# A change to a kernel

A Trainium2 kernel in Tile. Each change is traced through the code before it is run; then its result is given, and at the end why.

## The inputs

From the reference program:

~~~python
D_MODEL = 1024
BATCH = 1
SEQ = 512
DEPTH = 1
A_HEADS = 8
A_HEAD_DIM = 64
A_WIDTH = A_HEADS * A_HEAD_DIM
DILATED_PATTERNS = ((128, 1), (512, 4), (2048, 16))
BAND_BLOCK = 128
REL_BUCKETS = 32
REL_MAX_DIST = 2048
M_HEADS = 8
M_NOPE = 64
M_ROPE = 32
M_V = 64
M_Q_LORA = 768
M_KV_LORA = 256
M_WIDTH = M_HEADS * M_V
ROPE_THETA = 10000.0
Q_BLOCK = 128
D_FF = -(-8 * D_MODEL // (3 * 256)) * 256
N_MOD = 6
EPS = 1e-6
NEG_INF = -1e30
IN_SIZES = (3 * A_WIDTH, M_Q_LORA, M_KV_LORA, M_ROPE, D_MODEL, D_MODEL)
IN_WIDTH = 3 * A_WIDTH + M_Q_LORA + M_KV_LORA + M_ROPE + 2 * D_MODEL
IN_SPLIT_POINTS = (3 * A_WIDTH,
                   3 * A_WIDTH + M_Q_LORA,
                   3 * A_WIDTH + M_Q_LORA + M_KV_LORA,
                   3 * A_WIDTH + M_Q_LORA + M_KV_LORA + M_ROPE,
                   3 * A_WIDTH + M_Q_LORA + M_KV_LORA + M_ROPE + D_MODEL)
DEPTH_2 = 2
GRID_W = 64
CTX_LEN = 256
MIX_WIDTH = D_MODEL
FOURIER_WIDTH = MIX_WIDTH // 4
F_OFF = 0
def setup_inputs(seed=0):
    out = dict(first_inputs(seed))
    for name, value in second_inputs(seed + 1).items():
        if name != "x":
            out[name + "_2"] = value
    return out
def setup_inputs(seed=0):
    import zlib
    import numpy as np
    out = dict(_drawn_inputs(seed))
    spreads = {}
    factors = {'rel_bias': 3.728,
     'b_ada': 2.903,
     'g_mix': 8.0,
     'g_q_lora': 8.0,
     'g_kv_lora': 8.0,
     'g_ffn': 3.269,
     'ctx_2': 4.459,
     'norm1_g_2': 8.0,
     'norm2_g_2': 6.864,
     'q_norm_g_2': 8.0,
     'k_norm_g_2': 8.0}
    for name, (base, spread) in spreads.items():
        noise = np.random.default_rng([zlib.crc32(name.encode()), seed]).standard_normal(out[name].shape)
        drawn = base * np.exp(spread * noise) if base else spread * noise
        out[name] = __import__('jax').numpy.asarray(drawn.astype(out[name].dtype))
    for name, factor in factors.items():
        out[name] = (out[name] * factor).astype(out[name].dtype)
    return out
~~~

## The kernel

This version passes the check below. Parts that the changes do not touch are left out, as marked.

~~~python
import contextlib
import itertools
import math
import numpy as np
import concourse.bass as bass
import concourse.tile as tile
from concourse import bacc as _bacc
from concourse import mybir
from concourse._compat import with_exitstack
from concourse.bass_utils import run_bass_kernel_spmd
F32 = mybir.dt.float32
F32R = mybir.dt.float32r
# ... lines 13 to 17 left out
P = 128
T = 512
TC = 256
D = 1024
KD = D // P
EPS = 1e-6
NEG = -1e30
NE = 16
TWO_PI = 2.0 * math.pi
# ... lines 27 to 30 left out
def _two_pi_parts():
    parts, rest = [], TWO_PI
    for _ in range(3):
# ... lines 34 to 39 left out
def _constants():
    f4 = np.float32
    eye = np.eye(P, dtype=f4)
# ... lines 43 to 79 left out
    mult = ((dist >= 0) & (dist <= 128)).astype(int) + ((dist >= 0) & (dist % 4 == 0)) + ((dist >= 0) & (dist % 16 == 0))
# ... lines 81 to 101 left out
    inv = (f4(10000.0) ** (-np.arange(0, 64, 2, dtype=f4) / f4(64))).astype(f4)
    row, col = (t // 64).astype(f4), (t % 64).astype(f4)
    ax = np.zeros((2, P, T))
    for p in range(P):
        ang = (row if p < 64 else col) * inv[p % 32]
        ax[0, p] = np.cos(ang)
        ax[1, p] = np.sin(ang) * (-1.0 if p % 64 < 32 else 1.0)
# ... lines 109 to 118 left out
class Kern:
    def __init__(self, ctx, tc, a):
        self.ctx, self.tc, self.nc, self.a = ctx, tc, tc.nc, a
# ... lines 122 to 136 left out
    def nm(self, s):
        self.n += 1
        return f"{s}_{self.n}"
# ... lines 140 to 144 left out
    def u(self, dt=F32, pool=None):
        return (pool or self.up).tile([P, 512], dt, tag="u", name=self.nm("u"))
# ... lines 147 to 160 left out
            t = self.tmp.tile([P, T], F32, tag="tmp", name=self.nm("t"))
# ... lines 162 to 168 left out
    def mmp(self, tag="mm", shape=(P, 512)):
        return self.ps.tile(list(shape), F32, tag=tag, name=self.nm(tag))
    def copy(self, out, in_):
        self.flip ^= 1
        if self.flip:
            self.nc.scalar.copy(out, in_)
        else:
            self.nc.vector.tensor_copy(out, in_)
    def load_w(self, src, kt, cols):
        t = self.wp.tile([P, 2048], F32, tag="W", name=self.nm("W"))
# ... lines 179 to 182 left out
        wh, wl = self.sp.tile([P, 2048], F32R, tag="S", name=self.nm("wh")).rearrange("p (s k c) -> s p k c", s=2, c=P)
        for to, of, n in pieces:
# ... lines 185 to 199 left out
    def mm3(self, ps, wh, wl, x, kt, k0=0):
# ... lines 201 to 207 left out
    def split(self, ps, n, scale=None, pool=None):
# ... lines 209 to 217 left out
    def square_into(self, accs, t, i, n, scale=1.0, parts=1, alone=False):
        nc = self.nc
        if alone:
            accs.append(self.scratch(n))
            nc.scalar.activation(accs[-1], t, AF.Square, scale=scale)
        elif i < parts:
            if len(accs) <= i:
                accs.append(self.unit(n)[:, :n])
            nc.scalar.activation(accs[i], t, AF.Square, scale=scale)
        else:
            sq = self.scratch(n)
            nc.scalar.activation(sq, t, AF.Square, scale=scale)
            eng = nc.gpsimd if i % parts else nc.vector
            eng.tensor_tensor(accs[i % parts], accs[i % parts], sq, ALU.add)
    def sums(self, accs, n, ps=None):
        nc = self.nc
        if ps is None:
            ps = self.mmp("aux")[:, : n // P]
        for t in range(n // P):
            for i, acc in enumerate(accs):
                nc.tensor.matmul(ps[:, t : t + 1], acc[:, t * P : t * P + P], self.ones[:, 0:1], start=i == 0, stop=i == len(accs) - 1)
        return ps
# ... lines 240 to 247 left out
        for _ in range(3):
# ... lines 249 to 252 left out
    def rstd(self, ps, width, keep=False):
        w = ps.shape[1]
        ms = self.sm(16)[:, :w]
        out = self.const([P, w], name="inv") if keep else self.sm(16)[:, :w]
        self.nc.vector.tensor_scalar(ms, ps, 1.0 / width, EPS, ALU.mult, ALU.add)
        return self.rsqrt(ms, out)
    def spread(self, cols, n, out=None, tag="aux"):
        nc = self.nc
        ps = self.mmp(tag)[:, :n]
        for t in range(0, n // P, 2):
            dg = self.small.tile([P, 2, P], F32, tag="diag", name=self.nm("diag"), bufs=2)
            c, e = cols[:, t : t + 2], self.eye
            c = bass.AP(tensor=c.tensor, offset=c.offset, ap=[list(x) for x in c.ap] + [[0, P]])
            e = bass.AP(tensor=e.tensor, offset=e.offset, ap=[list(e.ap[0]), [0, 2], list(e.ap[1])])
            self.last = nc.vector.tensor_tensor(dg, e, c, ALU.mult).ins
            nc.tensor.matmul(ps[:, t * P : t * P + TC], self.ones, dg, start=True, stop=True)
        if out is None:
            out = self.unit(n)[:, :n]
        nc.scalar.copy(out, ps)
        return out
    def modulated(self, x, n, g, b, inv, pool=None, out=None):
# ... lines 274 to 297 left out
        ps = self.mmp("aux")
# ... lines 299 to 306 left out
        self.eye, self.flipm, self.swap, self.selr, self.cd, self.sd = (c[:, i * P : (i + 1) * P] for i in range(6))
# ... lines 308 to 310 left out
        self.ones = self.const([P, P], name="ones")
# ... lines 312 to 329 left out
        ps, qn, kn = self.transposed_rows([rows(a["pool_scale_2"]), rows(a["q_norm_g_2"]), rows(a["k_norm_g_2"])])
# ... lines 331 to 333 left out
    def gemv(self, w, vs, bias, mod, secs, wide=False):
        nc = self.nc
        for s in secs:
            if wide:
                accs = [self.ap.tile([P, D], F32, tag="acc", name=self.nm("acc")) for _ in range(2)]
            else:
                accs = [self.u()]
            for i in range(4):
                wt = self.wp.tile([P, 2, D], F32, tag="W", name=self.nm("G"))
# ... lines 343 to 348 left out
        ps = self.mmp("aux")
# ... lines 350 to 380 left out
        ps = self.mmp("aux")
# ... lines 382 to 395 left out
        for _ in range(n):
# ... lines 397 to 403 left out
        for _ in range(n):
# ... lines 405 to 433 left out
        ps = self.mmp()
# ... lines 435 to 448 left out
            t = self.wp.tile([P, 2048], F32, tag="W", name=self.nm("X"))
# ... lines 450 to 460 left out
        self.xT = [big[k // 4][:, k % 4, :] for k in range(KD)]
        return self.load_T(self.a["x"][0], T, self.xT)
    def load_ctx(self):
        t = self.cx.tile([P, KD, TC], F32, tag="ctx", name="ctxT")
# ... lines 465 to 468 left out
        pr = self.pp.tile([P, 512], F32, tag="P", name=self.nm("P"))[:, :n]
# ... lines 470 to 491 left out
    def block1(self):
# ... lines 493 to 501 left out
        ps = self.mmp("O")
# ... lines 503 to 515 left out
        accs = []
# ... lines 517 to 521 left out
        inv = self.spread(self.rstd(self.sums(accs, T, self.mmp("S")[:, :4]), D), T, tag="S")
# ... lines 523 to 527 left out
        mod = lambda s: self.mod1[:, 8 * s : 8 * s + 8]
# ... lines 529 to 544 left out
            t = self.wp.tile([P, 2048], F32, tag="W", name=self.nm("rev")).rearrange("p (h c) -> p h c", c=512)
# ... lines 546 to 607 left out
        zero = self.tmp.tile([P, T], F32, tag="tmp", name=self.nm("zero"))
# ... lines 609 to 614 left out
        st = {}
# ... lines 616 to 634 left out
        ps = self.mmp()
        self.mm3(ps, wh, wl, h, KD)
        pr = self.tmp.tile([P, 512], F32, tag="tmp", name=self.nm("pr"))
        nc.vector.tensor_tensor(pr, ps, ek, ALU.mult)
        ps = self.mmp()
        nc.tensor.matmul(ps, self.selr, pr, start=True, stop=True)
# ... lines 641 to 721 left out
        def to_x(m, ps, q=slice(0, T)):
# ... lines 723 to 734 left out
        first = [self.load_w(w[:, 0:256], KD, 256) for w in (wg, wu)]
        h = [[self.u(F32R) for _ in range(KD)] for _ in range(2)]
        for q, inv in zip(HALVES, invs):
# ... lines 738 to 750 left out
        def after(q):
# ... lines 752 to 754 left out
            ms, inv = self.sm(16)[:, :4], self.const([P, 4], name="inv")
# ... lines 756 to 761 left out
        for nt in (8, 8, 6):
# ... lines 763 to 773 left out
                    t = self.tmp.tile([P, 512], F32, tag="tmp", name=self.nm("sg"))
# ... lines 775 to 802 left out
            if f0 == 8 * P:
                C = Stream("c", TC, 1, 32, self.cT)
                accs = []
# ... lines 806 to 812 left out
        self.nc.scalar.activation(qg, ps, AF.Identity, scale=gain)
# ... lines 814 to 818 left out
        t = self.tmp.tile([P, T], F32, tag="tmp", name=self.nm("t"))[:, :n]
# ... lines 820 to 824 left out
        sq = self.tmp.tile([P, T], F32, tag="tmp", name=self.nm("sq"))[:, :n]
# ... lines 826 to 841 left out
            tab = self.wp.tile([P, 2048], F32, tag="W", name=self.nm("dft"))
# ... lines 843 to 854 left out
    def pool_diffs(self, st, i):
# ... lines 856 to 865 left out
        add = lambda o, x, lo, hi, d0, d1: nc.gpsimd.tensor_tensor(o[:, lo:hi], x[:, lo + d0 : hi + d0], x[:, lo + d1 : hi + d1], ALU.add)
# ... lines 867 to 892 left out
            pr = self.pp.tile([P, 768], F32, tag="P", name=self.nm("P"))[:, :nk]
# ... lines 894 to 912 left out
    def ctx_norm(self, layer, C):
        mod = lambda s: self.mod2[layer][:, 1, 8 * s : 8 * s + 8]
        C.h = self.modulated(C.xT, TC, self.gain(self.n1[layer], mod(1)), mod(0), self.spread(C.inv, TC), pool=self.yp)
    def front(self, layer, streams, last):
        nc, a = self.nc, self.a
        X, C = streams
        X.fine = C.fine = not last
        mod = lambda st, s: self.mod2[layer][:, st.v, 8 * s : 8 * s + 8]
        X.pool, C.pool = self.up, self.yp
        w_in = a["w_in_2"][layer]
        order = (2, 3, 4, 5, 1, 0) if last else (4, 5, 2, 3, 1, 0)
        ahead = self.first if last else self.ahead(w_in[:, 256 * order[0] :], KD)
# ... lines 925 to 928 left out
        nc.gpsimd.dma_start(wf, a["w_fourier_2"][layer].rearrange("(k p) c -> p k c", p=P))
        wpool = self.tmp.tile([P, 2, P], F32, tag="wpool", name=self.nm("wpool"), bufs=1)
        nc.gpsimd.memset(wpool, 0.0)
        for g in range(4):
            r = 64 * (g % 2)
            nc.gpsimd.dma_start(wpool[r : r + 64, g // 2, r : r + 64], a["w_pool_2"][layer, g])
        if layer == 0:
            gain = self.gain(self.n1[layer], mod(X, 1))
            g = self.const([P, 8], name="gain")
            nc.vector.tensor_tensor(g, gain, self.g_fin, ALU.mult)
            X.h = [[self.u(F32R) for _ in range(KD)] for _ in range(2)]
            for q, inv in zip(HALVES, self.inv12):
                self.modulated(part(X.xT, q), TC, g, mod(X, 0), self.spread(inv, TC), out=[part(t, q) for t in X.h])
            fin = self.u()
            for q, inv in zip(HALVES, self.inv1):
                self.spread(inv, TC, fin[:, q])
        kt = [self.kv.tile([P, 768], F32, tag="K", name=self.nm("K")) for _ in range(2)]
        vt = [self.kv.tile([P, 6, P], F32, tag="V", name=self.nm("V")) for _ in range(2)]
        act = [X] if last else [X, C]
        for st in streams:
            st.q, st.f, st.p, st.mix = [], [], [], [None] * 8
            st.ms, st.sc, st.nsc = self.sm(16), self.sm(16), self.sm(16)
        def project(i, st, ps):
            n = st.n
            nt = n // P
            k0 = 0 if st is X else T
            if 8 <= i < 10:
                sq, qg = self.head_square(ps, n), self.gained(ps, n, self.kn[layer])
                yield
                inv = self.rstd(self.sums([sq], n), P)
                kg = self.turned(qg, n) if st is X else qg
                yield
                row = self.spread(inv, n, self.tmp.tile([P, T], F32, tag="tmp", name=self.nm("row"))[:, :n])
                nc.vector.tensor_tensor(kt[i - 8][:, k0 : k0 + n], kg, row, ALU.mult)
            elif i >= 10:
                t = self.tmp.tile([P, T], F32, tag="tmp", name=self.nm("v"))[:, :n]
                self.copy(t, ps)
                yield
                tp = self.mmp("T")
                for j in range(nt):
                    nc.tensor.transpose(tp[:, j * P : j * P + P], t[:, j * P : j * P + P], self.eye)
                self.copy(vt[i - 10][:, k0 // P : (k0 + n) // P, :], tp[:, :n].rearrange("p (j q) -> p j q", q=P))
            elif i >= 4:
                hd = i - 4
                sq, qg = self.head_square(ps, n), self.gained(ps, n, self.qn[layer])
                yield
                ms = st.ms[:, hd * nt : hd * nt + nt]
                nc.vector.tensor_scalar(ms, self.sums([sq], n), 1.0 / P, EPS, ALU.mult, ALU.add)
                st.q.append(self.turned(qg, n) if st is X else qg)
                if hd == 3:
                    w = 4 * nt
                    self.rsqrt(st.ms[:, :w], st.sc[:, :w])
                    nc.vector.tensor_scalar(st.sc[:, :w], st.sc[:, :w], P**-0.5, None, ALU.mult)
                    nc.vector.tensor_scalar(st.nsc[:, :w], st.sc[:, :w], -1.0, None, ALU.mult)
            else:
                t = self.unit(n)[:, :n]
                self.copy(t, ps)
# ... lines 986 to 994 left out
        for c in order:
            first = c == order[0]
            if c == 4 and last:
                self.ctx_norm(layer, C)
            raw = None if first else self.load_w(w_in[:, c * 256 : c * 256 + 256], KD, 256)
            todo = [(o, st) for o in (0, 1) for st in (C, X) if st in act or c >= 4]
            sets = ahead if first else [None] * 2
            if c == order[0] == 4:
                todo = [(0, C), (1, C), (0, X), (1, X)]
            for o, st in todo:
                sets[o] = sets[o] or self.split_w(raw, KD, [(0, o * P, P)])
                if first and st is X:
# ... lines 1007 to 1012 left out
                else:
                    ps = self.mmp("S" if st is C else "mm", (P, 1024) if st is C else (P, 512))[:, : st.n]
# ... lines 1015 to 1019 left out
            if c == 2:
                for k in range(2):
# ... lines 1022 to 1024 left out
                    self.copy(af[:, k, :], ps)
            if c == 5 and layer == 0:
                for k in range(KD):
                    nc.vector.scalar_tensor_tensor(X.xT[k], X.xT[k], self.g_fin[:, k : k + 1], fin, ALU.mult, ALU.mult)
                self.dbg("x2", self.xT[0])
        while late:
            advance()
        def behind():
            if not last:
                for hd in range(4):
                    yield from self.attend(C, hd, kt[hd // 2], vt[hd // 2], T, TC)
            for st in act[::-1]:
                yield from self.fourier(st, st.f, af)
            for st in act[::-1]:
                yield from self.pooled(st, wpool, self.pscale[layer])
        bg = behind()
        for hd in range(4):
            for _ in self.attend(X, hd, kt[hd // 2], vt[hd // 2], 0, 768):
                next(bg, 0)
                next(bg, 0)
        for _ in bg:
            pass
        for st in act:
            self.router(layer, st)
        for st in act:
            st.mixs = ([m[0][:, : st.n] for m in st.mix], [m[1][:, : st.n] for m in st.mix])
            st.accs = []
            def to_x(m, ps, st=st):
                nc.vector.scalar_tensor_tensor(st.xT[m], ps, mod(st, 2)[:, m : m + 1], st.xT[m], ALU.mult, ALU.add)
                self.square_into(st.accs, st.xT[m], m, st.n, alone=m == 7)
                if st is C and m % 2:
                    next(toks, 0)
            self.lo = nc.vector if st is X else nc.gpsimd
            self.dense(a["w_out_2"][layer], KD, st.mixs, st.n, to_x)
            self.lo = nc.vector
            self.dbg(st.name + f"a{layer}", st.xT[0])
            if st is C:
                for _ in toks:
                    pass
                self.fetch(X, 0)
            self.route(layer, st, st is act[-1])
            if st is C:
                list(self.gather(X, True))
            elif not last:
                toks = self.tokens(st)
        if last:
# ... lines 1071 to 1073 left out
    def router(self, layer, st):
        nc, a = self.nc, self.a
        mod = lambda s: self.mod2[layer][:, st.v, 8 * s : 8 * s + 8]
        st.g, st.b = self.gain(self.n2[layer], mod(4)), mod(3)
        tw = lambda: self.unit(TC)[:, 0:TC].rearrange("p (k e) -> p k e", e=32)
        wide = lambda t: bass.AP(tensor=t.tensor, offset=t.offset, ap=[list(x) for x in t.ap] + [[0, NE]])
        wr, gw = tw(), tw()
        nc.gpsimd.dma_start(wr[:, :, 0:NE], a["w_router_2"][layer].rearrange("(k p) e -> p k e", p=P))
        nc.gpsimd.memset(gw, 0.0)
        nc.gpsimd.tensor_tensor(gw[:, :, 0:NE], wr[:, :, 0:NE], wide(st.g), ALU.mult)
        nc.gpsimd.tensor_tensor(wr[:, :, 0:NE], wr[:, :, 0:NE], wide(st.b), ALU.mult)
        ps = self.mmp("aux")
        for k in range(KD):
            nc.tensor.matmul(ps[:, 0:NE], self.ones, wr[:, k, 0:NE], start=k == 0, stop=k == KD - 1)
        bw = self.const([P, NE], name="bw")
        nc.vector.tensor_copy(bw, ps[:, 0:NE])
        gb, rows = self.const([P, 2, 8], name="gb"), self.unit(TC)
        nc.vector.tensor_copy(gb[:, 0, :], st.g)
        nc.vector.tensor_copy(gb[:, 1, :], st.b)
        ps = self.mmp("aux")
        for h in range(2):
            nc.tensor.transpose(ps[0:8, h * P : h * P + P], gb.rearrange("p v (i h) -> p (v i) h", h=2)[:, :, h], self.eye)
        nc.vector.tensor_copy(rows[0:8, 0:TC], ps[0:8, 0:TC])
        st.gb = self.const([P, 2, 8], name="gb")
        ps = self.mmp("aux")
        for j in range(2):
            nc.tensor.transpose(ps[:, 8 * j : 8 * j + 8], rows[0:8, j:TC:2], self.eye[0:8, 0:8])
        nc.vector.tensor_copy(st.gb.rearrange("p v (i j) -> p j v i", j=2), ps[:, 0:16].rearrange("p (j v i) -> p j v i", j=2, v=2))
        st.router = gw, bw
    def route(self, layer, st, toks):
# ... lines 1104 to 1106 left out
        mod = lambda s: self.mod2[layer][:, st.v, 8 * s : 8 * s + 8]
        gw, bw = st.router
        lg = self.mmp("T")[:, :n]
        for k in range(KD):
            q = k % 4
            nc.tensor.matmul(lg[32 * q : 32 * q + 32, :], gw[:, k, :], st.xT[k], start=k < 4, stop=k >= 4)
        wide = lambda t: bass.AP(tensor=t.tensor, offset=t.offset, ap=[list(x) for x in t.ap] + [[0, NE]])
        lq = self.tmp.tile([P, T], F32, tag="tmp", name=self.nm("lq"))[:, :n]
        (nc.vector.tensor_copy if st.cap == 32 else nc.scalar.copy)(lq, lg)
        st.inv = inv = self.rstd(self.sums(st.accs, n), D)
        ps = self.mmp("aux")
        for t in range(nt):
            nc.tensor.matmul(ps[:, t * NE : t * NE + NE], lq[:, t * P : t * P + P], self.sel16, start=True, stop=True)
        aff = self.rp.tile([P, 4, NE], F32, tag="aff" + st.name, name=self.nm("aff"), bufs=1)[:, :nt, :]
        for t in range(nt):
            nc.vector.scalar_tensor_tensor(aff[:, t, :], ps[:, t * NE : t * NE + NE], inv[:, t : t + 1], bw, ALU.mult, ALU.add)
# ... lines 1123 to 1126 left out
        nc.vector.tensor_reduce(sm, aff, AX.X, ALU.add)
        nc.vector.reciprocal(sm, sm)
        nc.vector.tensor_tensor(aff, aff, wide(sm), ALU.mult)
        per = P // st.cap
        st.affx = self.rp.tile([P, 4, NE // per, per + 1], F32, tag="affx" + st.name, name=self.nm("affx"), bufs=1)[:, :nt]
        tp = self.mmp("aux")
        for t in range(nt):
            nc.tensor.transpose(tp[0:NE, t * P : t * P + P], aff[:, t, :], self.eye)
        work, mask = self.unit(n)[0:NE, :n], self.unit(n)[0:NE, :n]
        for r in range(st.cap // 8):
            m8, src = self.sm(8), work if r else tp[0:NE, :n]
            nc.vector.max(m8[0:NE, :], src)
            nc.vector.match_replace(work, m8[0:NE, :], src, -1.0)
            if r == 0:
                for t in range(nt):
                    nc.gpsimd.tensor_copy(st.affx[:, t, :, 0:per], aff[:, t, :].rearrange("p (g j) -> p g j", j=per))
                    tk = self.tok[:, t : t + 1]
                    nc.gpsimd.tensor_copy(st.affx[:, t, :, per], bass.AP(tensor=tk.tensor, offset=tk.offset, ap=[list(tk.ap[0]), [0, NE // per]]))
            if r == 0 and toks:
                for _ in self.tokens(st):
                    pass
        nc.vector.tensor_scalar(mask, work, 0.0, None, ALU.is_lt)
        nc.vector.tensor_tensor_scan(work, mask, mask, 0.0, ALU.add, ALU.bypass)
        nc.vector.tensor_tensor(work, work, mask, ALU.mult)
        tp = self.mmp("aux")
        for t in range(nt):
            nc.tensor.transpose(tp[:, t * NE : t * NE + NE], work[:, t * P : t * P + P], self.eye[0:NE, 0:NE])
        st.slot = self.rp.tile([P, 4, NE], F32, tag="slot" + st.name, name=self.nm("slot"), bufs=1)[:, :nt, :]
        nc.vector.tensor_copy(st.slot, tp[:, : nt * NE].rearrange("p (t e) -> p t e", e=NE))
    def tokens(self, st):
        nc, inv = self.nc, st.inv
        st.hh, st.hl = [], []
        for t in range(st.n // P):
            tp = self.mmp("S", (P, 1024))
            for k in range(KD):
                nc.tensor.transpose(tp[:, k * P : k * P + P], st.xT[k][:, t * P : t * P + P], self.eye)
            if st.fine:
                for c in range(2):
                    o = self.u()
                    nc.scalar.activation(o, tp[:, 512 * c : 512 * c + 512], AF.Copy, scale=inv[:, t : t + 1])
# ... lines 1167 to 1169 left out
            hh, hl = ([self.u(F32R, st.pool) for _ in range(2)] for _ in range(2))
            for c in range(2):
                src = tp[:, 512 * c : 512 * c + 512]
                full = self.tmp.tile([P, T], F32, tag="tmp", name=self.nm("full"))
                nc.scalar.activation(hh[c], src, AF.Copy, scale=inv[:, t : t + 1])
                nc.scalar.activation(full, src, AF.Copy, scale=inv[:, t : t + 1])
# ... lines 1176 to 1179 left out
    def chosen(self, st, e0):
        nc = self.nc
        nt, cap = st.n // P, st.cap
        w = st.span * cap
        oh = [self.unit(2 * w, F32R)[:, : 2 * w].rearrange("p (t c) -> p t c", c=w) for _ in range(nt // 2)]
        st.oh = [oh[t // 2][:, t % 2, :] for t in range(nt)]
        for t in range(nt):
            s = st.slot[:, t, e0 : e0 + st.span]
            s = bass.AP(tensor=s.tensor, offset=s.offset, ap=[list(x) for x in s.ap] + [[0, cap]])
            io = self.iota[:, :cap]
            io = bass.AP(tensor=io.tensor, offset=io.offset, ap=[list(io.ap[0]), [0, st.span], list(io.ap[1])])
            nc.vector.tensor_tensor(st.oh[t].rearrange("p (e s) -> p e s", s=cap), s, io, ALU.is_equal)
    def picks(self, st, e0):
        nc = self.nc
        nt, cap = st.n // P, st.cap
        w, per = st.span * cap, P // cap
        st.next = [], [], [], []
        for g in range(w // P):
            ps = self.mmp("aux")[:, : per + 1]
            for t in range(nt):
                nc.tensor.matmul(ps, st.oh[t][:, g * P : g * P + P].bitcast(F32), st.affx[:, t, e0 // per + g, :], start=t == 0, stop=t == nt - 1)
            gt, ix = (self.rp.tile([P, 1], F32, tag=x + st.name, name=self.nm(x), bufs=2 * w // P) for x in ("gt", "ix"))
            it = self.rp.tile([P, 1], I32, tag="it" + st.name, name=self.nm("it"), bufs=2 * w // P)
            nc.vector.tensor_copy(it, ps[:, per : per + 1])
            nc.vector.tensor_copy(ix, ps[:, per : per + 1])
            for j in range(per):
                r = slice(j * cap, j * cap + cap)
                nc.vector.tensor_copy(gt[r, :], ps[r, j : j + 1])
                if st.fine:
                    g1 = self.rp.tile([P, 1], F32, tag="g1" + st.name, name=self.nm("g1"), bufs=2 * st.span)
                    i1 = self.rp.tile([P, 1], I32, tag="i1" + st.name, name=self.nm("i1"), bufs=2 * st.span)
                    nc.vector.tensor_copy(g1[0:cap, :], ps[r, j : j + 1])
                    nc.vector.tensor_copy(i1[0:cap, :], ps[r, per : per + 1])
                    st.next[3].append((g1[0:cap, :], i1[0:cap, :]))
            for o, x in zip(st.next, (gt, ix, it)):
                o.append(x)
    def fetch(self, st, e0):
# ... lines 1217 to 1219 left out
        st.rows = [t[:, D * g : D * g + D] for g in range(2)]
        for r, it in zip(st.rows, st.next[2]):
            self.nc.gpsimd.indirect_dma_start(r, None, self.a["tokens_" + st.name], bass.IndirectOffsetOnAxis(it, 0))
    def gather(self, st, act=False):
        nc = self.nc
        nt, w = st.n // P, st.span * st.cap
        st.xe = []
        for k in range(KD):
            ps = self.mmp()[:, :w]
            i = 0
            for g, r in enumerate(st.rows if st.fine else ()):
                c = 256 * (k // 2) + k % 2
                nc.tensor.transpose(ps[:, g * P : g * P + P], r[:, c : c + 255 : 2], self.eye)
            for t in range(0 if st.fine else nt):
                for src in (st.hh, st.hl):
                    c = 256 * (k % 4 // 2) + k % 2
                    nc.tensor.matmul(ps, src[t][k // 4][:, c : c + 255 : 2], st.oh[t], start=i == 0, stop=i == 2 * nt - 1)
                    i += 1
            if k * w % T == 0:
                row = self.u()
            x = row[:, k * w % T : k * w % T + w]
            if act or k % 2:
                nc.scalar.activation(x, ps, AF.Identity, scale=st.gb[:, 0, k : k + 1], bias=st.gb[:, 1, k : k + 1])
            else:
# ... lines 1244 to 1256 stand in the diff
                sc = self.unit(st.n, F32R)
                self.nc.vector.tensor_scalar(sc, self.row[:, : st.n], ix, None, ALU.is_equal)
            scs.append(sc)
        st.out = (scs, st.here[0])
    def load_e(self, src, i):
        pool, tag, bufs = self.places[self.turn % len(self.places)]
        self.turn += 1
# ... lines 1264 to 1276 stand in the diff
    def experts(self, layer, streams):
        nc, a = self.nc, self.a
        mod = lambda st, s, layer=layer: self.mod2[layer][:, st.v, 8 * s : 8 * s + 8]
        later = []
        self.row = self.u()
        nc.gpsimd.dma_start(self.row, a["token"])
        ws = [a[w][layer] for w in ("w_gate_2", "w_up_2", "w_down_2")]
        for e in range(NE):
            for st in streams:
                if e % st.span == 0:
                    if st.fine:
                        st.here = st.next
                    if e or st is not streams[-1]:
                        st.cur = st.xe
                if st.cap == 64 and e % 4 == 1 and e + 3 < NE:
                    if st.fine:
                        self.fetch(st, e + 3)
                    else:
                        self.chosen(st, e + 3)
# ... lines 1296 to 1304 stand in the diff
                    if not st.fine:
                        continue
                    if e == NE - P // st.cap and wi == 1:
                        back = self.summed(st, mod(st, 5))
# ... lines 1309 to 1318 stand in the diff
                wts = {}
                for i, st in steps:
                    if i not in wts:
                        wts[i] = self.load_e(ws[wi][e], i)
                    for j in range(2):
                        k = 2 * i + j
                        if wi < 2:
                            if wi == 0 and st is streams[-1] and next(ready, 0) is None:
                                st.cur = st.xe
                            lhs = st.cur[k][:, e % st.span * st.cap : (e % st.span + 1) * st.cap]
                            if st.fine:
# ... lines 1330 to 1343 stand in the diff
                        list(self.gather(st))
                    if wi == 0:
                        st.hid = self.xp.tile([P, w], F32, tag="hid" + st.name, name=self.nm("hid"), bufs=2)
                        nc.scalar.activation(st.hid, st.ps, AF.Silu)
                    elif wi == 1:
                        nc.vector.tensor_tensor(st.hid, st.ps, st.hid, ALU.mult)
                        tp = self.mmp()
                        for i in range(w // P):
                            c = 256 * (i // 2) + i % 2
                            nc.tensor.transpose(tp[:, i * P : i * P + P], st.hid[:, c : c + 255 : 2], self.eye)
                        ht = self.xp.tile([P, w], F32, tag="ht" + st.name, name=self.nm("ht"), bufs=2)
                        self.copy(ht, tp[:, :w])
                        if st.fine:
                            v = ht.rearrange("p (g b q t) -> p b q g t", b=2, q=4, t=32)
                            st.lhs = [v[:, k % 2, k // 2] for k in range(KD)]
                        else:
                            nw = w // P
                            st.lhs = [ht[:, P * (k % nw) + st.cap * (k // nw) : P * (k % nw) + st.cap * (k // nw) + st.cap] for k in range(KD)]
                    else:
                        per = P // st.cap
                        r = e % per
                        if st.fine and e < NE - per:
                            self.add_rows(st, e)
                            continue
                        if r == 0:
                            st.y32 = self.xp.tile([P, D], F32, tag="y32" + st.name, name=self.nm("y32"), bufs=2 if st.fine else 1)
                        end = layer == 0 and e == NE - 1
                        with self.tc.issue_after(self.last) if end and st.cap == 32 else contextlib.nullcontext():
                            n = 32 if st.fine else st.cap
# ... lines 1373 to 1380 stand in the diff
                                    for _ in later.pop():
                                        pass
                if wi == 1:
                    while later:
                        for _ in later.pop(0):
                            pass
    def add_rows(self, st, e):
        nc, cap = self.nc, st.cap
        gate, token = st.here[3][e % st.span]
        y = self.xp.tile([P, D], F32, tag="y32" + st.name, name=self.nm("y32"), bufs=2)
        for g in range(cap // 32):
            for s in range(4):
                self.copy(y[32 * g : 32 * g + 32, 256 * s : 256 * s + 256], st.ps[32 * s : 32 * s + 32, 256 * g : 256 * g + 256])
        nc.gpsimd.tensor_scalar(y[0:cap, :], y[0:cap, :], gate, None, ALU.mult)
        nc.gpsimd.indirect_dma_start(self.a["sums_" + st.name], bass.IndirectOffsetOnAxis(token, 0), y[0:cap, :], None, compute_op=ALU.add)
    def summed(self, st, gv):
        nc = self.nc
        rows = []
        for t in range(st.n // P):
            if t % 2 == 0:
                y = self.yp.pool.tile([P, 4 * T], F32, tag="y", name=self.nm("sums"), bufs=2)
            rows.append(y[:, D * (t % 2) : D * (t % 2) + D])
            nc.gpsimd.dma_start(rows[-1], self.a["sums_" + st.name][t * P : t * P + P, :])
        yield
        for k in range(KD):
            ps = self.mmp()[:, : st.n]
            for t, r in enumerate(rows):
                nc.tensor.transpose(ps[:, t * P : t * P + P], r[:, k * P : k * P + P], self.eye)
            nc.vector.scalar_tensor_tensor(st.xT[k], ps, gv[:, k : k + 1], st.xT[k], ALU.mult, ALU.add)
            yield
    def scatter(self, st, g, gv, norm):
        nc = self.nc
        sc, gate = st.out[0][g], st.out[1][g]
        parts = [st.y32]
        if not norm:
            yh = self.xp.tile([P, D], F32R, tag="yh" + st.name, name=self.nm("yh"), bufs=1)
            yl = self.xp.tile([P, D], F32R, tag="yl" + st.name, name=self.nm("yl"), bufs=1)
            nc.scalar.activation(yh, st.y32, AF.Identity, scale=gate)
            nc.vector.scalar_tensor_tensor(yl, st.y32, gate, yh.bitcast(F32), ALU.mult, ALU.subtract)
            parts = [yh, yl]
# ... lines 1421 to 1427 stand in the diff
                        nc.tensor.matmul(ps, y[:, k * P : k * P + P], sc[:, q], start=y is parts[0], stop=y is parts[-1])
# ... lines 1429 to 1437 stand in the diff
                        g1 = self.gain(self.n1[1], self.mod2[1][:, 0, 8:16])
                        row = self.spread(st.inv, TC)
# ... lines 1440 to 1456 stand in the diff
            self.nc.gpsimd.dma_start(o, t)
class Stream:
    def __init__(self, name, n, v, cap, xT):
        self.name, self.n, self.v, self.cap, self.xT = name, n, v, cap, xT
        self.fine = True
        self.span = 2 * P // cap
class Units:
    def __init__(self, pool):
        self.pool, self.left = pool, []
    def tile(self, shape, dt, tag, name):
        if not self.left:
            t = self.pool.tile([P, 4 * T], dt, tag="y", name=name, bufs=2)
            self.left = [t[:, T * i : T * i + T] for i in range(4)]
        return self.left.pop(0)
class Pools:
    def __init__(self, ctx, tc, name, bufs):
        self.bufs = bufs
        self.pools = {t: ctx.enter_context(tc.tile_pool(name=name + t, bufs=1, space=PSUM, reuse_waits="tile")) for t in bufs}
    def tile(self, shape, dt, tag, name):
        return self.pools[tag].tile(shape, dt, tag=tag, name=name, bufs=self.bufs[tag])
def program(tc, a, upto=9):
    from contextlib import ExitStack
    with ExitStack() as ctx:
# ... lines 1480 to 1483 left out
        with ExitStack() as c1:
            pools(c1, wp=("w1", 5), tmp=("t1", 3), pp=("p1", 3), up=("u1", 39), ap=("a1", 3))
            k.ps = Pools(c1, tc, "ps1", {"aux": 2, "O": 1, "T": 1, "mm": 2, "S": 2})
# ... lines 1487 to 1491 left out
        pools(ctx, wp=("w2", 3), up=("u2", 35), rp=("r2", 1))
        X, C = Stream("x", T, 0, 64, k.xT), k.C
        for layer in range(2):
            last = layer == 1
            k.half = {}
            with ExitStack() as c2:
                pools(c2, kv=("kv2", 2), pp=("p2", 2), tmp=("t2", 3))
                k.ps = Pools(c2, tc, f"ps2_{layer}", {"aux": 1, "mm": 2, "T": 1, "S": 2} if last else {"aux": 1, "T": 1, "S": 2, "mm": 2})
                k.front(layer, [X, C], last)
            k.half = {}
            with ExitStack() as c3:
                pools(c3, xp=("x2", 1), **({} if last else {"tmp": ("t3", 3)}))
                tags = {"aux": 1, "mm": 3, "ax": 2} if last else {"aux": 1, "ax": 2, "ac": 2, "mm": 3}
                k.ps = Pools(c3, tc, f"ps3_{layer}", tags)
                k.turn = 0
                k.places = ([(k.cx, "ctx", 1)] + [(k.yp.pool, "y", 2)] * 2 if last else []) + [(k.wp, "W", 3)] * 3 + [(k.sp, "S", 2)] * 2 + ([(k.xp, "W", 3)] * 3 if last else [])
# ... lines 1508 to 1515 stand in the diff
    "w_router_2 w_gate_2 w_up_2 w_down_2"
).split()
def kernel(**inputs):
    nc = _bacc.Bacc("TRN2", target_bir_lowering=False, num_devices=1, dynamic_dma_scratch_size=8192)
    arrays, aps = {}, {}
    def give(name, value):
        value = np.ascontiguousarray(value)
        arrays[f"in_{name}_dram"] = value
        aps[name] = nc.dram_tensor(f"in_{name}_dram", value.shape, mybir.dt.from_np(value.dtype), kind="ExternalInput").ap()
    for name in NAMES:
        give(name, np.asarray(inputs[name]))
    for name, value in _constants().items():
        give("const_" + name, value)
        aps[name] = aps["const_" + name]
    aps["scr"] = nc.dram_tensor("bias_scratch", (8, 640), F32, kind="Internal").ap()
    for name, n in (("x", T), ("c", TC)):
        for table in ("tokens_", "sums_"):
            aps[table + name] = nc.dram_tensor(table + name, (n, D), F32, kind="Internal").ap()
    aps["out"] = nc.dram_tensor("out_0_dram", (1, T, D), F32, kind="ExternalOutput").ap()
# ... lines 1535 to 1538 left out
~~~

## The check

Each version is built for the chip and then run in the instruction-level simulator with its race detector on. The run must end, and the outputs must be finite and agree with the reference within bounds. A version can fail by a data race, a semaphore race, a deadlock, NaN or inf, wrong values, a read of memory that it has not written, or a refusal by the build. The simulator fills memory that was never written with NaN and refuses most reads of bytes that still belong to an earlier tile. Tile gives a tile its slot at its first write; tiles of one tag take their slots in the order in which the code first writes them, while other ready work may be reordered; a deadlock over slots is found when the kernel is built.

## Change 1, to the kernel above

~~~diff
--- before.py
+++ after.py
@@ -1244,13 +1244,13 @@
                 nc.vector.tensor_scalar(x, ps, st.gb[:, 0, k : k + 1], st.gb[:, 1, k : k + 1], ALU.mult, ALU.add)
             st.xe.append(x)
             yield
-    def spreaders(self, st):
+    def spreaders(self, st, end):
         scs = []
         for ix in st.here[1]:
             if st.fine and ix is not st.here[1][-1]:
                 scs.append(None)
                 continue
-            if st.fine:
+            if end and ix is st.here[1][-1]:
                 sc = self.unit(st.n)
                 self.nc.vector.tensor_scalar(sc, self.row[:, : st.n], ix, st.here[0][-1], ALU.is_equal, ALU.mult)
             else:
@@ -1264,13 +1264,14 @@
         t = pool.tile([P, 4 * T], F32, tag=tag, name=self.nm("E"), bufs=bufs).rearrange("p (k c) -> p k c", c=D)
         self.nc.sync.dma_start(t, src[256 * i : 256 * i + 256, :].rearrange("(p k) c -> p k c", p=P))
         return t
-    def tokens_times(self, st, ps, lhs, wt, j, first, last):
+    def tokens_times(self, st, ps, lhs, wt, j, first, last, two=None):
         nc = self.nc
         if st.fine:
             for g in range(st.cap // 32):
                 for q in range(4):
-                    nc.tensor.matmul(ps[32 * q : 32 * q + 32, 256 * g : 256 * g + 256], lhs[:, g, :],
-                                     wt[:, j, 256 * q : 256 * q + 256], start=first and g == 0, stop=last, skip_group_check=True)
+                    p, c = (two, 0) if g and two is not None else (ps, 256 * g)
+                    self.product = nc.tensor.matmul(p[32 * q : 32 * q + 32, c : c + 256], lhs[:, g, :], wt[:, j, 256 * q : 256 * q + 256],
+                                                    start=first and (g == 0 or p is not ps), stop=last, skip_group_check=True).ins
         else:
             for q in range(2):
                 nc.tensor.matmul(ps[64 * q : 64 * q + 64, :], lhs, wt[:, j, 512 * q : 512 * q + 512], start=first, stop=last)
@@ -1296,9 +1297,22 @@
                         list(self.gather(st))
                 if st.fine and st.cap == 64 and e % 4 == 3 and e + 1 < NE:
                     list(self.gather(st))
+            if layer and e == NE - 2:
+                self.gv = self.xp.tile([P, D], F32, tag="gv", name=self.nm("gv"), bufs=1)
+                for c in (0, 4):
+                    self.spread(mod(streams[0], 5)[:, c : c + 4], T, self.gv[:, P * c : P * c + T])
+            if layer and e == NE - 1:
+                self.xk = []
+                for t in range(4):
+                    for c in range(2):
+                        ps = self.mmp()
+                        for k in range(4):
+                            nc.tensor.transpose(ps[:, k * P : k * P + P], self.xT[4 * c + k][:, t * P : t * P + P], self.eye)
+                        self.xk.append(self.u())
+                        self.copy(self.xk[-1], ps)
             ready = iter(()) if e else self.gather(streams[-1])
             for wi in range(3):
-                if layer == 0 and (e, wi) == (NE - 1, 1):
+                if layer == 0 and (e, wi) == (NE - 2, 2):
                     raw = self.load_w(a["w_in_2"][1][:, 512:768], KD, 256)
                     self.first = [self.split_u(raw, KD, o) for o in (0, P)]
                 for st in streams:
@@ -1309,10 +1323,12 @@
                         next(back)
                         st.back = back
                     if e == NE + 1 - P // st.cap and wi:
-                        for _ in itertools.islice(st.back, 4):
-                            pass
+                        with self.tc.issue_after(self.product):
+                            for _ in itertools.islice(st.back, 4):
+                                pass
                 for st in streams:
                     st.ps = self.mmp("a" + st.name)[:, : 512 if st.cap == 64 else 256]
+                    st.two = self.mmp("ax") if layer == 0 and (e, wi) == (NE - 1, 2) and st.cap == 64 else None
                 steps = [(i, st) for i in range(4) for st in streams]
                 if (e, wi) in ((0, 0), (NE - 1, 2)):
                     steps = [(i, st) for st in streams for i in range(4)]
@@ -1330,14 +1346,14 @@
                                 lhs = lhs.rearrange("p (g t) -> p g t", t=32)
                         else:
                             lhs = st.lhs[k]
-                        self.tokens_times(st, st.ps, lhs, wts[i], j, k == 0, k == KD - 1)
+                        self.tokens_times(st, st.ps, lhs, wts[i], j, k == 0, k == KD - 1, st.two)
                 for st in streams:
                     w = 512 if st.cap == 64 else 256
                     if wi == 1 and e % st.span == 0 and (not st.fine or e == NE - st.span):
                         if not st.fine:
                             self.picks(st, e)
                             st.here = st.next
-                        self.spreaders(st)
+                        self.spreaders(st, e == NE - st.span)
                     if wi == 1 and st.cap == 32 and e == 6:
                         self.fetch(st, e + 2)
                     if wi == 1 and st.cap == 32 and e == 7:
@@ -1373,8 +1389,19 @@
                             c = 8 * n
                             for g in range(st.cap // n):
                                 for s in range(D // c):
-                                    self.copy(st.y32[st.cap * r + n * g : st.cap * r + n * g + n, c * s : c * s + c], st.ps[n * s : n * s + n, c * g : c * g + c])
-                            if r == per - 1:
+                                    to, of = st.y32[st.cap * r + n * g : st.cap * r + n * g + n, c * s : c * s + c], st.ps[n * s : n * s + n, c * g : c * g + c]
+                                    if st.two is not None:
+                                        if g:
+                                            nc.scalar.copy(to, st.two[n * s : n * s + n, 0:c])
+                                        else:
+                                            nc.vector.tensor_copy(to, of)
+                                    elif layer and e >= NE - per:
+                                        nc.vector.tensor_tensor(to, of, self.gv[n * s : n * s + n, c * s : c * s + c], ALU.mult)
+                                    else:
+                                        self.copy(to, of)
+                            if layer and e == NE - 1:
+                                self.store(st.y32, st.out[0][-1])
+                            elif r == per - 1:
                                 later.append(self.scatter(st, e % st.span // per, mod(st, 5), end))
                                 next(later[-1])
                                 if e == NE - 1:
@@ -1421,7 +1448,7 @@
         yield
         for q in HALVES[: st.n // TC] if norm else (slice(0, st.n),):
             with self.tc.issue_after(self.last) if q.start else contextlib.nullcontext():
-                accs = []
+                accs, ss = [], self.mmp("aux")[:, :2] if norm else None
                 for k in range(KD):
                     ps = self.mmp()[:, : q.stop - q.start]
                     for y in parts:
@@ -1429,9 +1456,11 @@
                     x = st.xT[k][:, q]
                     nc.vector.scalar_tensor_tensor(x, ps, gv[:, k : k + 1], x, ALU.mult, ALU.add)
                     if norm:
-                        self.square_into(accs, x, k, TC, parts=2, alone=k > 5)
+                        self.square_into(accs, x, k, TC, alone=True)
+                        for t in range(2):
+                            nc.tensor.matmul(ss[:, t : t + 1], accs[k][:, t * P : t * P + P], self.ones[:, 0:1], start=k + t == 0, stop=k == KD - 1, skip_group_check=True)
             if norm:
-                st.inv = self.rstd(self.sums(accs, TC), D, keep=True)
+                st.inv = self.rstd(ss, D, keep=True)
                 if st.cap == 64:
                     if q.start == 0:
                         st.h = [[self.u(F32R) for _ in range(KD)] for _ in range(2)]
@@ -1440,17 +1469,14 @@
                     else:
                         row = self.spread(st.inv, TC)
                     self.modulated(part(st.xT, q), TC, g1, self.mod2[1][:, 0, 0:8], row, out=[part(t, q) for t in st.h])
-    def store(self):
-        nc = self.nc
-        out = self.a["out"][0]
-        for t in range(4):
-            for c in range(2):
-                ps = self.mmp()
-                for k in range(4):
-                    nc.tensor.transpose(ps[:, k * P : k * P + P], self.xT[4 * c + k][:, t * P : t * P + P], self.eye)
-                o = self.u()
-                self.copy(o, ps)
-                nc.sync.dma_start(out[t * P : t * P + P, 512 * c : 512 * c + 512], o)
+    def store(self, y, sc):
+        nc = self.nc
+        for c in range(2):
+            for t in range(4):
+                ps, x = self.mmp(), self.xk[2 * t + c]
+                nc.tensor.matmul(ps, sc[:, t * P : t * P + P], y[:, T * c : T * c + T], start=True, stop=True)
+                nc.vector.tensor_tensor(x, ps, x, ALU.add)
+                nc.sync.dma_start(self.a["out"][0][t * P : t * P + P, T * c : T * c + T], x)
     def dbg(self, name, t):
         o = self.a.get("dbg_" + name)
         if o is not None:
@@ -1508,8 +1534,6 @@
                 k.experts(layer, [X] if last else [X, C])
                 k.dbg(f"xb{layer}", k.xT[0])
                 k.dbg(f"cb{layer}", C.xT[0])
-                if last:
-                    k.store()
 NAMES = (
     "x c positions rel_bias w_ada b_ada g_mix w_in g_q_lora w_uq g_kv_lora w_ukv w_up_a w_up_b w_o g_ffn w_gate w_up w_down g_final "
     "c_2 ctx_2 c_ctx_2 ada_w_2 ada_b_2 norm1_g_2 norm2_g_2 w_in_2 w_fourier_2 w_pool_2 pool_scale_2 q_norm_g_2 k_norm_g_2 w_out_2 "
~~~

### Trace

Step 1. Hunks in order.
- `spreaders(st, end)`: the F32 gate-scaled spreader now follows `end`, so layer 1 gets one too.
- `tokens_times`: optional second PSUM tile `two`; the last matmul is kept in `self.product`.
- `experts` top: `gv` (xp, [P,1024] F32, bufs 1) at layer 1, e=14; eight `xk` units at e=15.
- `self.first` moves from (15,1) to (14,2).
- `summed` runs under `issue_after(self.product)`; `st.two` is a second "ax" tile.
- y32 copies: split over `ps` and `two`, or multiplied by `gv`; `store` is called inside `experts`.
- `scatter`: squares summed through `ss` in "aux", matmul by matmul.
- `store` rewritten; its call in `program` removed.

Step 2. Spreaders. X has cap 64 and span 4; C has cap 32 and span 8. Layer 0 is fine, and the call needs `e == NE - st.span`, so `end` is True and only the last ix is built: as before. In layer 1, e=0, 4, 8 give `end` False and F32R one-hots. At e=12, group 0 is F32R and group 1 is F32, `row == ix` times `st.here[0][-1]`. Does any F32R partner meet the F32 spreader? `scatter` at e=13 takes index `13 % 4 // 2 = 0`, which is F32R with yh and yl. Index 1 goes only to `self.store(st.y32, st.out[0][-1])`, and y32 is F32. Dtypes agree, and both pointer scalars are F32.

Step 3. Does `two` get its start flags right? At (15,2) in layer 0, X has g=0 to `ps`, columns 0:256, start at k=0. For g=1, `p, c = (two, 0)` and start is `first and (g == 0 or p is not ps)`, True at k=0. Each q writes its own 32-partition quadrant, so each start clears only that quadrant of that bank. When `two` is None, g=1 has start False, onto bits cleared by g=0 at the same q, and overwrites at k=0. The sums hold.

Step 4. "ax" slots. There are two in layer 0. At (15,2) `ps` takes one and `two` the other. The older holders are the tiles of (15,0), read by the Silu, and (15,1), read by the multiply with `st.hid`; both reads precede in code. No wait points forward. The "ac" tag of C is separate.

Step 5. Reads of `two`. n=32, c=256; g=1 reads `st.two[n * s : n * s + n, 0:c]` for s=0..3 on ScalarE, and g=0 reads `ps` on VectorE. These are different banks, so the collision rule of the Trainium skill's "PSUM — Partial Sum Buffer" is not met. Destinations are rows 64–95 for g=0 and 96–127 for g=1 of y32. `add_rows` leaves through `continue` only for e < 14, where `two` is None.

Step 6. Can `issue_after(self.product)` close a cycle? X enters at e=15 and C at e=13, with wi 1 or 2, in layer 0 only because of `if not st.fine: continue`. `self.product` is then the last matmul of the previous wi, already traced and in the fine branch. The transposes gain a backward-pointing PE edge. The product depends only on earlier weights, `st.ps` and lhs. `.ins` is the form already stored in `self.last`. The chain stays acyclic.

Step 7. `self.first` at (14,2): one W load and two splits, in code order before that wi's `load_e`. The body of `split_u` is left out; by shape it would hold about eight units. With xe 4+4, row and the spreaders that is roughly 19 of 35 during e=15. X.h adds 16 at the end, when xe has had its last read at (15,0). The end state is the one the later placement also reached. No new peak shows.

Step 8. `ss`. For k=0, t=0 start is True and clears the whole bank's bits over four quadrants; k=0, t=1 has start False and overwrites column 1. At k=3 both add. At k=7 both carry stop. A second start would erase the other column's bits, but `start=k + t == 0` gives exactly one. This is the single-`first_mm` idiom of the Trainium skill's "PSUM — Partial Sum Buffer". `rstd(ss, ...)` sees width 2, as `sums` gave. "aux" has one slot: is another aux tile asked for while `ss` is open? In the k loop only `self.mmp()` ("mm") appears, and there is no yield; `spread` comes after `rstd` has read `ss`. The q=256 half then takes the slot again.

Step 9. Scratch. `alone=True` for eight k appends `self.scratch(n)` and squares into it; `accs[k]` is then k's own tile. Each is read by two matmuls before the next is written in code, so three tmp buffers rotate. The body of `scratch` is left out; it was already called for k=2..7.

Step 10. `gv`. At e=14, c=0 and 4: `spread` takes four columns of `mod(...)[:, c : c + 4]`, makes two diagonal pairs, and copies 512 columns to `gv[:, 0:512]` and `gv[:, 512:1024]`. Every row holds the gain of feature k*128+p at that column. That is the feature order of `scatter`, where `y[:, k * P : k * P + P]` meets `gv[:, k : k + 1]`. The layer-1 "aux" slot is closed by the ScalarE copy.

Step 11. The multiply. n=64, c=512, g=0, s=0,1: PSUM `of` starts at partition 64s, gv at 64s, out at 64r. One PSUM tensor and one SBUF tensor is legal on VectorE. e=14 writes rows 0:64 and e=15 rows 64:128 of the same y32, allocated at r=0, so all of y32 is written before `store`.

Step 12. Does `xk` miss an update? The scatter appended at e=13 is drained at (14,1) by `while later`. Transposes at e=15 follow it in code, and Tile orders them by xT. e=14 appends nothing (r=0), and e=15 goes to `store`. So xk has all contributions but those of experts 14 and 15, which y32 holds.

Step 13. `store`. `xk` is appended t outer, c inner; `self.xk[2 * t + c]` matches. `sc[:, t*P:...]` as lhsT and y as rhs give [tokens, 512 features]; the gate is inside sc, the gain inside y. The addition reads PSUM and x and writes x in place elementwise, then the DMA reads it. All eight 128x512 blocks of out are written once.

Step 14. Units in layer 1 at e=15: hh and hl (16) were last read by the gather at e=11, so eight xk beside row, xe and sc fit in 35. No deadlock.

Step 15. Space. `gv` adds 4 KiB to xp in layer 1, near W 24, y32/yh/yl 12, hid/ht 8, or 48 KiB in all. With W 24, units 70 and rp about 4 that is about 146 KiB, plus ctx, y, S and xT near 56 and constants. The constant pools stand in left-out lines, so the total cannot be formed; it looks several KiB below the limit, not certainly.

Step 16. Weighing. No printed line produces a fault. The riskiest new access is the interleaved accumulation in `ss`, closed by `start=k + t == 0`. Next is the y32/xk split of the last two experts, closed by `while later` at (14,1). The open risk is the 4 KiB of `gv`, a build refusal if it bites. The forecast is a pass.

Verdict before the run: it passes the check (chance of passing: 82 in 100).

### Result

The version passed the check. It also gave the right result on a Trainium2 chip.

## Why change 1 passed

A near version deadlocked:

~~~text
DeadlockException: Deadlock detected!
Tile E_3135_18560 (needed by I-18561, InstDMACopy from kernel.py::1265) is waiting for a slot of tag 'ctx' of pool 'ctx' (bufs=1); all of that tag's slots are held by ctxT_891.
Tile t_2659_16439 (needed by I-16440, InstActivation from kernel.py::222) is waiting for a slot of tag 'tmp' of pool 't3' (bufs=3); all of that tag's slots are held by t_2650_16412, t_2653_16421, t_2656_16430.
Tile wh_2782_16989 (needed by I-16990, InstTensorCopy from kernel.py::186) is waiting for a slot of tag 'S' of pool 'split' (bufs=2); all of that tag's slots are held by wh_2751_16856, wh_2758_16900.
[cut]
~~~

From that version to this one:

~~~diff
--- before.py
+++ after.py
@@ -1449,5 +1449,5 @@
         for q in HALVES[: st.n // TC] if norm else (slice(0, st.n),):
             with self.tc.issue_after(self.last) if q.start else contextlib.nullcontext():
-                accs = []
+                accs, ss = [], self.mmp("aux")[:, :2] if norm else None
                 for k in range(KD):
                     ps = self.mmp()[:, : q.stop - q.start]
@@ -1458,6 +1458,8 @@
                     if norm:
                         self.square_into(accs, x, k, TC, alone=True)
+                        for t in range(2):
+                            nc.tensor.matmul(ss[:, t : t + 1], accs[k][:, t * P : t * P + P], self.ones[:, 0:1], start=k + t == 0, stop=k == KD - 1, skip_group_check=True)
             if norm:
-                st.inv = self.rstd(self.sums(accs, TC), D, keep=True)
+                st.inv = self.rstd(ss, D, keep=True)
                 if st.cap == 64:
                     if q.start == 0:
~~~

The easiest place to break is the life of the squares in `scatter` when `norm` is set. `self.square_into(accs, x, k, TC, alone=True)` writes into a fresh `self.scratch(n)` for each of eight k. The `tmp` pool of that phase, `t3`, has three buffers.

In this version both matmuls into `ss` follow inside the k loop, so a square has its last reader before the next is written, and the slots rotate. The accumulation stays right because `start=k + t == 0` clears the bank once. No other `aux` tile is requested until `rstd(ss, D, keep=True)` has read the sum.

The near version differs only there: `st.inv = self.rstd(self.sums(accs, TC), D, keep=True)` came after the loop, so all eight squares had to stay live. The message shows it: `t_2659_16439`, needed by an `InstActivation`, waits for `tmp` of pool `t3` (bufs=3), held by `t_2650_16412`, `t_2653_16421` and `t_2656_16430`. A fourth `tmp` tile waits for three whose readers come later. The names rise by 3 from one `t` to the next, where one `mm` and one `t` per k would give 2, so two 256-column squares probably share a tile; the eight squares then need four tiles. The rule comes from the message and the stated slot order. The waits of `E_3135_18560` and `wh_2782_16989` are likely downstream of it.

In the kernel before the change, `parts=2, alone=k > 5` protected this place: squares 0 and 1 lived in units, 2 to 5 were added into them, and only 6 and 7 stayed in `tmp`.

The trace in hindsight. Step 9 decided it: each square "is read by two matmuls before the next is written in code". Step 8 closed the `ss` flags and the single `aux` slot. Step 16 ranked the flags as the main risk and did not name the slot rotation.

Step 9 calls `accs[k]` "k's own tile"; the names in the message suggest that two squares share one, which does not change its conclusion.

Step 7 is false where it says that xe "has had its last read at (15,0)". The branch `if wi < 2:` reads `st.cur` for wi 0 and 1, so the last read is at (15,1). X.h is written only after (15,2), so its conclusion stands.

Step 14 is false where it says hh and hl were "last read by the gather at e=11". The non-fine gather stands beside `self.chosen(st, e + 3)` under `e % 4 == 1 and e + 3 < NE`, so the last is at e=9; the `e % 4 == 3` gather needs `st.fine`. The units are free even earlier, so its conclusion stands.

Steps 7, 9 and 15 rested partly on left-out lines: `split_u`, `scratch` and the constant pools. The result settles the fit of `gv` and the unit slots.

To carry over. When partial results held in tiles of one rotating tag stop being folded into longer-lived accumulators, count how many such tiles are written before the first one's last reader in code, and compare that with the tag's bufs.
